# A change to a kernel

A Trainium2 kernel in raw Bass. Each change is traced through the code before it is run; then its result is given, and at the end why.

## The inputs

From the reference program:

~~~python
D_MODEL = 1024
BATCH = 1
SEQ = 1024
DEPTH = 2
DEC_BATCH = 1
DEC_SEQ = 32
PAST_LEN = 1024
CHUNK = 64
Q_BLOCK = 128
N_EVEN = (DEPTH + 1) // 2
N_ODD = DEPTH // 2
MLA_HEADS = 8
MLA_Q_LORA = 256
MLA_KV_LORA = 128
MLA_NOPE = 64
MLA_ROPE = 32
MLA_V = 64
ROPE_THETA = 10000.0
MLA_SCALE = (MLA_NOPE + MLA_ROPE) ** -0.5
SWA_HEADS = 8
SWA_KV_HEADS = 2
SWA_HD = 64
WINDOW = 128
WINDOW_CHUNKS = WINDOW // CHUNK
SWA_SCALE = SWA_HD ** -0.5
DSA_HEADS = 8
DSA_KV_HEADS = 2
DSA_HD = 128
IDX_HEADS = 8
IDX_DIM = 64
TOPK_MAX = 256
DSA_SCALE = DSA_HD ** -0.5
IDX_W_SCALE = (IDX_HEADS * IDX_DIM) ** -0.5
EVEN_IN = MLA_Q_LORA + MLA_KV_LORA + MLA_ROPE + (SWA_HEADS + 2 * SWA_KV_HEADS) * SWA_HD
EVEN_OUT = MLA_HEADS * MLA_V + SWA_HEADS * SWA_HD
ODD_IN = (DSA_HEADS + 2 * DSA_KV_HEADS) * DSA_HD + IDX_HEADS * IDX_DIM + IDX_DIM + IDX_HEADS
ODD_OUT = DSA_HEADS * DSA_HD
D_FF = 2816
CONV_W = 3
REL_BUCKETS = 32
REL_MAX_DIST = 1024
REL_HEADS = 8
LN_EPS = 1e-5
~~~

The reference program's inputs, by name, type and shape:

~~~text
x_prompt: float32 [1, 1024, 1024]
x_sample: float32 [1, 32, 1024]
cache_mla_latent: float32 [1, 1, 1024, 128]
cache_mla_kpe: float32 [1, 1, 1024, 32]
cache_swa_k: float32 [1, 1, 128, 2, 64]
cache_swa_v: float32 [1, 1, 128, 2, 64]
cache_dsa_k: float32 [1, 1, 1024, 2, 128]
cache_dsa_v: float32 [1, 1, 1024, 2, 128]
cache_dsa_idx_k: float32 [1, 1, 1024, 64]
state_ffn_conv: float32 [2, 1, 2, 5632]
c_prompt: float32 [1, 1024]
c_sample: float32 [1, 1024]
rel_bias: float32 [32, 8]
w_ada: float32 [2, 1024, 6144]
b_ada: float32 [2, 6144]
ln_mix_g: float32 [2, 1024]
ln_mix_b: float32 [2, 1024]
ln_ffn_g: float32 [2, 1024]
ln_ffn_b: float32 [2, 1024]
w_in_even: float32 [1, 1024, 1184]
g_q_lora: float32 [1, 256]
g_kv_lora: float32 [1, 128]
w_uq: float32 [1, 256, 768]
w_ukv: float32 [1, 128, 1024]
swa_sinks: float32 [1, 8]
w_out_even: float32 [1, 1024, 1024]
w_in_odd: float32 [1, 1024, 2120]
w_out_odd: float32 [1, 1024, 1024]
ffn_w_in: float32 [2, 1024, 5632]
ffn_conv_w: float32 [2, 3, 5632]
ffn_conv_b: float32 [2, 5632]
ffn_w_out: float32 [2, 2816, 1024]
~~~

## The kernel

This version passes the check below. Parts that the changes do not touch are left out, as marked.

~~~python
from contextlib import ExitStack, contextmanager
import numpy as np
import concourse.bass as bass
from concourse import mybir
F32 = mybir.dt.float32
F32R = mybir.dt.float32r
I32 = mybir.dt.int32
BF16 = mybir.dt.bfloat16
ALU = mybir.AluOpType
ACT = mybir.ActivationFunctionType
AX = mybir.AxisListType
P = 128
D = 1024
KT = D // P
TP, TS = 1024, 32
N = TP + TS
# ... lines 17 to 27 left out
HEADS = 8
# ... lines 29 to 38 left out
ODD_TILES = 15
VW = 256 + 8
SEQS = ((0, TP), (TP, N))
class Chain:
    def __init__(self, eng, sem):
        self.eng, self.sem, self.n, self.extra = eng, sem, 0, 0
    def link(self, ins, standing=None):
        self.issue(ins)
        self.wait(standing)
# ... lines 48 to 50 left out
    def wait(self, standing=None):
        self.eng.wait_ge(self.sem, self.extra + self.n)
        if standing:
            self.eng.sem_inc(standing, 1)
    @contextmanager
    def loop(self, rounds, per, first=0):
# ... lines 57 to 100 left out
def toeplitz(m, j0, width, rows=P):
    return bass.AP(m.biasd.tensor, REL_BASE - TP + j0,
                   [[REL_LEN - 1, rows], [P * REL_LEN, HEADS], [1, width]])
def down_stage(m, tag, wd, rhs, layer, part, ctx, restore=False):
# ... lines 105 to 112 left out
    S = {n: m.sem(f"down{tag}_{n}") for n in names}
# ... lines 114 to 116 left out
    with nc.Block() as block:
# ... lines 118 to 142 left out
        def _(act):
            for k in range(KT):
                nc.scalar.activation(xh[:, k], rhs[:, k], ACT.Copy).then_inc(S["x_hi"], 1)
            if restore:
                act.wait_ge(S["restored"], 16)
            for k in range(KT):
                nc.scalar.activation(m.xT[:, k], m.xT[:, k], ACT.Copy, scale=ALPHA).then_inc(S["scaled"], 1)
        @block.tensor
        def _(pe):
            def tiles(i, first):
                for u in range(2):
                    pe.wait_ge(S["w_lo"], i * 2 + (u + 1))
                    for t in range(NTOK):
                        bank, n = u * NTOK + t, 0
                        if not first:
                            pe.wait_ge(S["added"], i * BANKS + (bank - BANKS + 1))
# ... lines 159 to 170 left out
        def _(dve):
# ... lines 172 to 174 left out
            def tiles(i, last):
                for u in range(2):
                    for t in range(NTOK):
# ... lines 178 to 184 left out
                        ins.then_inc(S["added"], 1)
# ... lines 186 to 196 left out
def norm_stage(m, layer, part, split=None, final=False, ahead=()):
# ... lines 198 to 201 left out
    S = {n: m.sem(f"ln{tag}_{n}") for n in names}
    base = 48 * (layer + part) + 24 * (1 - part)
    SHARE = 4
    with ExitStack() as c:
        rs = m.sb("rs" + tag, [P, N], c)
        cols = [slice(t * NT, (t + 1) * NT) for t in range(NTOK)]
        with nc.Block() as block:
            @block.tensor
            def _(pe):
# ... lines 211 to 215 left out
                for t in range(NTOK):
# ... lines 217 to 220 left out
                    mm.then_inc(S["summed"], 1)
            @block.scalar
            def _(act):
# ... lines 224 to 230 left out
                for t in range(NTOK):
# ... lines 232 to 247 left out
                    if split:
                        act.wait_ge(S["h_act"], t + 1)
                        act.wait_ge(S["h_dve"], t + 1)
                        nc.scalar.activation(split[0][:, :, cols[t]], m.hT[:, :, cols[t]], ACT.Copy).then_inc(S["hi"], 1)
# ... lines 252 to 270 left out
            def _(dve):
# ... lines 272 to 276 left out
                def inverse(t):
                    dve.wait_ge(S["summed"], t + 1)
# ... lines 279 to 310 left out
def wait(eng, sem, value):
    if not isinstance(value, int) or value > 0:
        eng.wait_ge(sem, value)
# ... lines 314 to 342 left out
def ffn_stage(m, layer, hh, hl, ring, ctx):
# ... lines 344 to 359 left out
    S = {n: m.sem(f"ffn{layer}_{n}") for n in names}
    S["w_hi"] = w_hi
    def rounds(eng, kind, n, body, uniform):
        count = n if kind == "up" else KT // 2
        first = 0 if uniform else 1
# ... lines 365 to 371 left out
    with nc.Block() as block:
        @block.sync
        def _(sp):
            for kind, j, n, f, tiles, downs in plan.walk():
                def body(r):
                    for b in range(2):
# ... lines 378 to 380 left out
                        wait(sp, S["w_lo"], i - 1)
# ... lines 382 to 394 left out
        def _(pool):
# ... lines 396 to 403 left out
            for item in plan.walk():
                kind, j, n, f, tiles, downs = item
                def body(r):
# ... lines 407 to 418 left out
                    if kind == "up":
# ... lines 420 to 424 left out
                        wait(pool, S["convolved"], at)
                        wait(pool, S["kept"], at)
# ... lines 427 to 433 left out
        def _(pe):
# ... lines 435 to 454 left out
            for kind, j, n, f, tiles, downs in plan.walk():
                def body(r):
# ... lines 457 to 459 left out
                    for b in range(2):
                        i = tiles + 2 * r + b
                        pe.wait_ge(S["w_lo"], i + 1)
                        for t in range(NTOK):
                            bank = b * NTOK + t
                            cols = slice(t * NT, (t + 1) * NT)
                            first = isinstance(r, int) and r == 0
                            if kind == "up":
                                if first and downs and n > 1:
                                    wait(pe, S["added"], downs * KT * NTOK - UNITS + bank + 1)
                                else:
                                    wait(pe, S["u_moved"], (j + r) * UNITS + (bank + 1 - UNITS))
                                mm = product(bank, b, hh, hl, cols, range(KT), range(KT), KT)
                                mm.then_inc(S["u_ready"], 1)
                            else:
                                ups = plan.starts[f + 1] + 1 if f < 3 else FT
                                if first:
                                    if b == 0 and t == 0:
                                        pe.wait_ge(S["gated"], j + n)
                                    wait(pe, S["u_moved"], (ups - 1) * UNITS + bank + 1)
                                else:
                                    pe.wait_ge(S["added"], downs * (KT * NTOK) + r * UNITS + (bank + 1 - UNITS))
# ... lines 482 to 485 left out
        def _(act):
            for k in range(KT):
                nc.scalar.activation(m.xT[:, k], m.xT[:, k], ACT.Copy, scale=ALPHA).then_inc(S["scaled"], 1)
            act.wait_ge(S["zeroed"], 1)
            for kind, j, n, f, tiles, downs in plan.walk():
                if kind == "down":
                    continue
                def body(r):
# ... lines 494 to 503 left out
                    wait(act, S["gated"], at)
# ... lines 505 to 512 left out
        def _(dve):
# ... lines 514 to 522 left out
            for at_item, (kind, j, n, f, tiles, downs) in enumerate(items):
                count = n if kind == "up" else KT // 2
# ... lines 525 to 567 left out
                def down(r):
                    for b in range(2):
                        following(r, b)
                        for t in range(NTOK):
# ... lines 572 to 582 left out
                            ins.then_inc(S["added"], 1)
                if kind == "down" and downs == 0:
                    dve.wait_ge(S["scaled"], KT)
                if kind == "down" and downs:
                    dve.wait_ge(S["added"], downs * KT * NTOK)
# ... lines 588 to 603 left out
        self.nk = sum(t[1] for t in key_tiles)
# ... lines 605 to 609 left out
        self.groups = -(-len(key_tiles) // self.per)
        at, self.offsets = 0, []
        for col, size, v in key_tiles:
# ... lines 613 to 619 left out
        self.kb, self.col, self.score = kb, col, scratch[:, at:at + kb.nk]
# ... lines 621 to 623 left out
        self.rows = slice(0, kb.nq)
def attention_stage(m, tag, blocks, kind, q_of, k_of, v_of, dv, rows, out_tile, bias_w=0, bias_of=None,
# ... lines 626 to 628 left out
    sels = sels or {}
    names = ("q_staged", "s_ready", "max_ready", "p_ready", "t_ready", "t_moved", "o_ready", "o_moved",
             "inv_ready", "chain", "turns") + ("pchain", "pool_turns") * bool(bias_w)
    S = {n: m.sem(f"{tag}_{n}") for n in names}
# ... lines 633 to 635 left out
    with c:
# ... lines 637 to 646 left out
        for n, kb in enumerate(blocks):
# ... lines 648 to 662 left out
        def t_bank(p, t, u, g):
            first = t_group(p, t if isinstance(t, int) else 0, u)
            return p["kb"].t_banks[(first + g) % len(p["kb"].t_banks)]
        def slots(eng, p, slot, chain=None, per=0, peel=False):
            first = 1 if p["n"] == 0 or peel else 0
            if p["kb"].sample or unrolled:
                first = 3
# ... lines 670 to 684 left out
        def count(p, t, u):
# ... lines 686 to 688 left out
        def move(eng, p, t, u):
            kb, nq = p["kb"], p["kb"].nq
            if vector_moves:
                wait(eng, S["o_ready"], count(p, t, u) - 1)
# ... lines 693 to 704 left out
        def outputs_moved(eng, p, first):
            kb, nq = p["kb"], p["kb"].nq
            for g in range(OG):
                eng.wait_ge(S["t_ready"], first + g + 1)
# ... lines 709 to 712 left out
        with nc.Block() as block:
            @block.gpsimd
            def _(pool):
                chain = Chain(pool, S["pchain"]) if bias_w else None
                for p in plan:
# ... lines 718 to 720 left out
                    def body(t):
                        for u in range(2):
                            n = count(p, t, u)
                            wait(pool, S["s_ready"], n - 1)
                            if bias_w:
                                wait(pool, s_free, n - 1)
# ... lines 727 to 739 left out
                    first = 4 if kb.sample or unrolled else p["n"] == 0
                    for t in range(first):
                        body(t)
                    if first < 4:
                        with chain.loop(4, per, int(first)) if chain else pool.Fori(int(first), 4) as t:
                            body(t)
            @block.tensor
            def _(pe):
                def scores(p, t, u):
                    kb, n = p["kb"], count(p, t, u)
                    pe.wait_ge(S["q_staged"], n + 1)
                    wait(pe, s_free, n - 1)
                    s = kb.bank(ps, u)
                    for n0 in range(0, kb.nk, 512):
                        n1 = min(kb.nk, n0 + 512)
# ... lines 755 to 760 left out
                def transposes(p, t, u):
                    kb, nq = p["kb"], p["kb"].nq
                    pe.wait_ge(S["p_ready"], count(p, t, u) + 1)
                    for g in range(p["G"]):
                        wait(pe, S["t_moved"], t_group(p, t, u) + (g - len(kb.t_banks) + 1))
                        for j, (at, size, _) in enumerate(kb.offsets[g * kb.per:(g + 1) * kb.per]):
# ... lines 767 to 769 left out
                def values(p, t, u):
                    kb, nq, n = p["kb"], p["kb"].nq, count(p, t, u)
                    pe.wait_ge(S["t_moved"], t_group(p, t, u) + p["G"])
                    wait(pe, S["o_moved"], n if kb.wide else n - 1)
                    for j, (at, size, v) in enumerate(kb.offsets):
# ... lines 775 to 777 left out
                def outputs(p, first):
                    kb, nq = p["kb"], p["kb"].nq
                    pe.wait_ge(S["o_moved"], p["pair"] + 8)
                    for g in range(OG):
                        wait(pe, S["t_moved"], first + g - len(kb.t_banks) + 1)
                        bank = kb.t_banks[(first + g) % len(kb.t_banks)]
                        for j in range(min(4, OT - 4 * g)):
                            cols = slice((4 * g + j) * P, (4 * g + j + 1) * P)
# ... lines 786 to 804 left out
            def _(act):
                def exps(p, t, u):
                    kb, nq, n = p["kb"], p["kb"].nq, count(p, t, u)
                    act.wait_ge(S["max_ready"], n + 1)
                    wait(act, S["inv_ready"], n - 1)
                    if not bias_w:
                        prev = after(p, t, u, -2)
                        if prev:
                            wait(act, S["t_ready"], t_group(*prev) + prev[0]["G"])
                    src = prob[0:nq, u, 0:kb.nk] if bias_w else kb.bank(ps, u)
                    ins = nc.scalar.activation(prob[0:nq, u, 0:kb.nk], src, ACT.Exp, bias=stat[0:nq, u, 1:2],
                                               accum_out=stat[0:nq, u, 2:3])
# ... lines 817 to 820 left out
                def normed(p, t, u):
                    kb, nq, n = p["kb"], p["kb"].nq, count(p, t, u)
# ... lines 823 to 825 left out
                    nc.scalar.activation(osb[0:nq, p["n"] % 2, cols], ps[0:nq, kb.o_banks[u], 0:dv], ACT.Copy,
# ... lines 827 to 847 left out
            def _(dve):
                chain = Chain(dve, S["chain"])
                def maxima(p, t, u, meanwhile=None):
                    kb, nq, nk, n = p["kb"], p["kb"].nq, p["kb"].nk, count(p, t, u)
                    dve.wait_ge(S["s_ready"], n + 1)
                    s = kb.bank(ps, u)
                    wait(dve, S["p_ready"], n - 1)
                    if sink:
                        chain.issue(nc.vector.tensor_copy(stat[0:nq, u, 5:6], m.sinks[0:nq, bass.ds(t + 4 * u, 1)]))
                    if bias_w:
                        prev = after(p, t, u, -2)
                        if prev:
                            wait(dve, S["t_ready"], t_group(*prev) + prev[0]["G"])
                        dve.sem_inc(S["turns"], 1)
                        chain.issue(nc.vector.tensor_tensor_reduce(
                            out=prob[0:nq, u, 0:nk], in0=s, in1=bm[0:nq, u, 0:nk], scale=1.0,
                            scalar=stat[0:nq, u, 5:6] if sink else m.negs[0:nq],
                            op0=ALU.add, op1=ALU.max, accum_out=stat[0:nq, u, 0:1]))
                        if meanwhile:
                            inverse(*meanwhile)
                        chain.wait()
                        nc.vector.tensor_scalar(stat[0:nq, u, 1:2], stat[0:nq, u, 0:1], -1.0, None, ALU.mult) \
                            .then_inc(S["max_ready"], 1)
                    else:
                        if not kb.sample and not bias_added:
                            chain.link(nc.vector.memset(s[0:CHUNK, nk - CHUNK:nk], NEG))
# ... lines 874 to 879 left out
                def inverse(p, t, u):
                    nq, n = p["kb"].nq, count(p, t, u)
                    dve.wait_ge(S["p_ready"], n + 1)
                    wait(dve, S["o_moved"], n - 1)
                    if sink:
                        chain.link(nc.vector.tensor_tensor(stat[0:nq, u, 2:3], stat[0:nq, u, 2:3],
                                                           stat[0:nq, u, 4:5], ALU.add))
# ... lines 887 to 905 left out
def entry_stage(m, lat, kpe, cq, rope, qs, ks, vs, R):
    nc, d, ps = m.nc, m.d, m.ps
    with ExitStack() as c:
# ... lines 909 to 917 left out
        rows = m.sb("modrows", [P, 2, CW], c)
# ... lines 919 to 922 left out
        rel = m.sb("rel", [32, HEADS], c)
        onehot = rope[0:32].rearrange("p a n -> p (a n)")[:, 0:REL_LEN]
        relrow = kpe[0:HEADS, 0:REL_LEN]
# ... lines 926 to 930 left out
        S = {n: m.sem(n) for n in names}
# ... lines 932 to 952 left out
        assert chunks == CHUNKS
        with nc.Block() as block:
# ... lines 955 to 973 left out
            def _(act):
# ... lines 975 to 984 left out
                def chunk(n):
                    g, at = n // 2, slice(32 * (n % 2), 32 * (n % 2) + 2)
# ... lines 987 to 989 left out
                    nc.scalar.activation(rows[at, g % 2], ps[at, UB + n % 2], ACT.Copy).then_inc(S["rowed"], 1)
                def unit(q):
# ... lines 992 to 1005 left out
                    for to, src in pieces:
                        ins = nc.scalar.activation(to, src, ACT.Copy, scale=SWA_SCALE if name == "qs" else 1.0)
# ... lines 1008 to 1021 left out
            def _(pe):
                pe.wait_ge(S["rel_loaded"], 32)
                for q in range(3):
                    n0, n1 = q * 512, min(REL_LEN, (q + 1) * 512)
                    mm = nc.tensor.matmul(ps[0:HEADS, q, 0:n1 - n0], rel[:], onehot[:, n0:n1],
# ... lines 1027 to 1029 left out
                def chunk(n):
                    if n >= 2:
                        pe.wait_ge(S["rowed"], n - 1)
                    at = slice(32 * (n % 2), 32 * (n % 2) + 2)
# ... lines 1034 to 1081 left out
            def _(dve):
# ... lines 1083 to 1085 left out
                flat = ps[0:HEADS, 0:3, :].rearrange("p a b -> p (a b)")
                nc.vector.tensor_copy(relrow, flat[:, 0:REL_LEN]).then_inc(S["rel_ev"], 1)
                dve.wait_ge(S["par_loaded"], 16 * len(params))
                def turn(g):
# ... lines 1090 to 1092 left out
                    for q in range(2):
                        if g % 3 == 1:
                            ins = nc.vector.scalar_tensor_tensor(pick(m.mods)[:, q], src[:, q], 1.0, pick(bada)[:, q],
                                                                 ALU.add, ALU.add)
                        else:
                            ins = nc.vector.tensor_tensor(pick(m.mods)[:, q], src[:, q], pick(bada)[:, q], ALU.add)
                    ins.then_inc(S["mods_out"], 1)
                    if g == 1:
                        dve.wait_ge(S["mods_out"], 2)
                        dve.wait_ge(S["x_loaded"], 16)
                        for k in range(KT):
                            for s, (a, b) in enumerate(SEQS):
                                ins = nc.vector.tensor_scalar(m.hT[:, k, a:b], m.xT[:, k, a:b], m.mods[:, 8 + k, s:s + 1],
                                                              m.mods[:, k, s:s + 1], ALU.mult, ALU.add)
                            ins.then_inc(S["h_ready"], 1)
                def unit(q):
# ... lines 1109 to 1115 left out
                    if j == 0:
                        for s, c0, cn in segments(t):
                            to = t * NT + c0 if s == 0 else TP + PAST
                            src = slice(t * NT + c0, t * NT + c0 + cn)
                            ins = nc.vector.tensor_tensor(kpe[R, to:to + cn], ps[R, bank, c0:c0 + cn],
                                                          rope[R, 0, src], ALU.mult)
                    else:
                        src = slice(t * NT, (t + 1) * NT)
# ... lines 1124 to 1131 left out
                nc.vector.tensor_tensor(kpe[R, 0:TP], kpe[R, 0:TP], rot[R, 0:TP], ALU.add)
                new = kpe[R, TP + PAST:NKEYS]
                nc.vector.tensor_tensor(new, new, rot[R, TP:N], ALU.add)
def latent_norms(m, lat, kpe, cq, ks, vs, btile, R):
    nc, d, ps = m.nc, m.d, m.ps
    with ExitStack() as c:
        sq = m.sb("sqe", [P, 3, N], c)
        rs = m.sb("rse", [P, 2, N], c)
        S = {n: m.sem("ln_e_" + n) for n in ("squared", "summed", "chain", "inv", "root", "normed", "out", "bias_loaded")}
        with nc.Block() as block:
            @block.sync
            def _(sp):
# ... lines 1144 to 1150 left out
                for i, (to, src) in enumerate(outs):
# ... lines 1152 to 1164 left out
            def _(pe):
                for i, srcs in ((1, (2,)), (0, (0, 1))):
                    pe.wait_ge(S["squared"], 2 - i)
                    for t in range(NTOK):
                        for n, j in enumerate(srcs):
                            mm = nc.tensor.matmul(ps[:, i * NTOK + t, 0:NT], m.ones[:], sq[:, j, t * NT:(t + 1) * NT],
                                                  start=n == 0, stop=n == len(srcs) - 1)
                    mm.then_inc(S["summed"], 1)
            @block.vector
            def _(dve):
                chain = Chain(dve, S["chain"])
                chain.link(nc.vector.tensor_scalar(m.gq[:, 0:2], m.gq[:, 0:2], MLA_SCALE, None, ALU.mult))
                for i, factor in ((1, D / 128), (0, D / 256)):
                    dve.wait_ge(S["summed"], 2 - i)
                    for t in range(NTOK):
                        ins = nc.vector.tensor_scalar(rs[:, i, t * NT:(t + 1) * NT], ps[:, i * NTOK + t, 0:NT],
                                                      factor, RMS_EPS, ALU.mult, ALU.add)
# ... lines 1182 to 1194 left out
def even_mixer(m):
    d = m.d
    with ExitStack() as outer:
# ... lines 1198 to 1201 left out
        R = slice(64, 96)
        with ExitStack() as mid:
# ... lines 1204 to 1207 left out
            with ExitStack() as c:
                btile = m.sb("bswa", [P, HEADS, 256], c)
# ... lines 1210 to 1212 left out
                def rows(u):
                    return slice(64 * u, 64 * u + 64)
                def q_of(t, u, kb):
                    return row(qs[rows(u)], t)[:, kb.q0:kb.q0 + kb.nq]
                def bias_of(h, kb):
                    j0 = 0 if kb.sample or kb.nk == 256 else P
                    return row(btile[0:kb.nq], h)[:, j0:j0 + kb.nk]
# ... lines 1220 to 1223 left out
        with ExitStack() as c:
            q = m.sb("qmla", [96, HEADS, N], c)
            kT = m.sb("kmla", [96, HEADS, N], c)
            v = m.sb("vmla", [P, 9, 512], c)
            for part in range(2):
                with ExitStack() as cc:
                    rot = m.sb(f"rotq{part}", [P, 2, NT], cc)
                    wq = m.sb("wuq", [P, 2, HEADS, P], cc) if part == 0 else None
# ... lines 1232 to 1237 left out
                attention_stage(m, f"mla{part}", blocks, "mla",
# ... lines 1239 to 1241 left out
                                64, lambda u: slice(0, 96), 0, osb=cq)
    with ExitStack() as c:
        down_stage(m, "e", d["woe"], m.hT, 0, 0, c)
def mla_up(m, part, q, kT, v, wq, wkv, cq, lat, kpe, rope, rot, R):
    nc, ps, d = m.nc, m.ps, m.d
    names = ("w_loaded", "q_ready", "q_moved", "q_rot", "chain", "k_ready", "k_moved")
    S = {n: m.sem(f"up{part}_{n}") for n in names}
    l0, nk = (0, TP) if part == 0 else (TP, N)
    chunks = [(a, min(nk, a + 512)) for a in range(0, nk, 512)]
    vt = 8 if part == 0 else 9
    nunits = HEADS * NTOK if part == 0 else 0
    kunits = HEADS * len(chunks)
    with nc.Block() as block:
# ... lines 1255 to 1260 left out
        def _(pe):
            pe.wait_ge(S["w_loaded"], 32 if part == 0 else 16)
            def query(n):
                h, t = divmod(n, NTOK)
                cols = slice(t * NT, (t + 1) * NT)
# ... lines 1266 to 1268 left out
                for j, (r, w0, w1) in enumerate(((slice(0, 96), 0, 96), (R, 96, 128))):
# ... lines 1270 to 1273 left out
            def key(n):
# ... lines 1275 to 1282 left out
                else:
                    i = n - kunits
                    rows = min(P, nk - i * P)
# ... lines 1286 to 1294 left out
        def _(act):
            def query(n):
# ... lines 1297 to 1299 left out
                nc.scalar.activation(q[0:64, h, t * NT:(t + 1) * NT], ps[0:64, 2 * (n % 2), 0:NT], ACT.Copy) \
                    .then_inc(S["q_moved"], 1)
            def key(n):
                act.wait_ge(S["k_ready"], n + 1)
                bank = 4 + n % 4
                if n < kunits:
                    h, ci = divmod(n, len(chunks))
                    a, b = chunks[ci]
                    ins = nc.scalar.activation(kT[0:64, h, a:b], ps[0:64, bank, 0:b - a], ACT.Copy)
                else:
                    i = n - kunits
                    rows = min(P, nk - i * P)
                    ins = nc.scalar.activation(v[0:rows, i], ps[0:rows, bank, :], ACT.Copy)
# ... lines 1313 to 1319 left out
        def _(pool):
            nc.gpsimd.tensor_copy(kT[R, :, 0:nk], spread(kpe[R, l0:l0 + nk], HEADS))
        @block.vector
        def _(dve):
            chain = Chain(dve, S["chain"])
            for n in range(nunits):
                h, t = divmod(n, NTOK)
                cols = slice(t * NT, (t + 1) * NT)
# ... lines 1328 to 1330 left out
                nc.vector.tensor_tensor(q[R, h, cols], rot[R, 0], rot[R, 1], ALU.add).then_inc(S["q_rot"], 1)
                dve.wait_ge(S["q_rot"], n + 1)
def odd_mixer(m):
    nc, d = m.nc, m.d
    with ExitStack() as outer:
        qd = m.sb("qd", [P, HEADS, N], outer)
        with ExitStack() as inner:
# ... lines 1338 to 1343 left out
            sels, at = [], 0
            for kb in prompt + [sample]:
                if kb.nk > TOPK:
                    sels.append(Selection(kb, len(sels), at, scratch))
                    at += kb.nk
            spare = scratch[:, at:]
            with ExitStack() as c:
                ki = m.sb("ki", [P, NKEYS], c)
                qi = m.sb("qi", [P, 4, N], c)
                wi = m.sb("wi", [P, 9, HEADS], c)
# ... lines 1354 to 1362 left out
                odd_tiles(m, hh, hl, qd, kd, ki, qi, v, wi, sels, spare)
            btile = m.sb("bdsa", [P, HEADS, N], inner)
            for part in range(2):
                with ExitStack() as c:
# ... lines 1367 to 1372 left out
                    with nc.Block() as block:
# ... lines 1374 to 1377 left out
                        if part == 1:
                            @block.scalar
                            def _(act):
                                act.dma_start(keys[:, :, 0:PAST], d["c_dsak"]).then_inc(cl, 16)
                                act.dma_start(values[:, 0:8], d["c_dsav"]).then_inc(cl, 16)
                                nc.scalar.activation(keys[:, :, PAST:N], kd[:, :, TP:N], ACT.Copy)
                                nc.scalar.activation(values[0:TS, 8], v[0:TS, 8], ACT.Copy)
                                act.wait_ge(cl, 32)
                    attention_stage(m, f"dsa{part}", prompt if part == 0 else [sample], "dsa",
# ... lines 1387 to 1389 left out
                                    P, lambda u: slice(0, P), 0, bias_w=TP if part == 0 else N,
                                    bias_of=lambda h, kb: row(btile[0:kb.nq], h)[:, (0 if kb.sample else 7 * P - kb.q0):][:, 0:kb.nk],
                                    sels={n + 2: s for n, s in enumerate(sels[:-1])} if part == 0 else {0: sels[-1]},
                                    out=qd, unrolled=True)
        down_stage(m, "o", d["woo"], qd, 1, 0, outer, restore=True)
def odd_values(m, h, wv, loaded, v, wi):
    nc, ps = m.nc, m.ps
    ready, moved = m.sem("v_ready"), m.sem("v_moved")
    with nc.Block() as block:
# ... lines 1399 to 1410 left out
        def _(act):
            for i in range(9):
                rows = P if i < 8 else TS
                act.wait_ge(ready, i + 1)
                nc.scalar.activation(v[0:rows, i], ps[0:rows, i % 4, 0:256], ACT.Copy).then_inc(moved, 1)
                nc.scalar.activation(wi[0:rows, i], ps[0:rows, i % 4, 256:VW], ACT.Copy, scale=IDX_W_SCALE) \
                    .then_inc(moved, 1)
ODD_ORDER = (10, 11, 12, 13, 14, 8, 9, 0, 1, 2, 3, 4, 5, 6, 7)
INDEX_TILES = 5
OWN_BANKS = 4
# ... lines 1421 to 1434 stand in the diff
        raw = m.sb("wo_raw", [P, 2, KT, P], c)
        wh = m.sb("wo_hi", [P, 2, KT, P], c, F32R)
# ... lines 1437 to 1446 stand in the diff
            return past + (h // 2 + 1) * 2 * len(s.chunks) - (h % 2 == 0)
        with nc.Block() as block:
            @block.sync
            def _(sp):
                for i, j in enumerate(ODD_ORDER):
                    if i >= 2:
                        sp.wait_ge(S["w_lo"], i - 1)
                    sp.dma_start(raw[:, i % 2], d["wo"][j]).then_inc(loaded[i % 2], 16)
                    if i == 1:
                        sp.dma_start(m.xsave, m.xT[:]).then_inc(S["x_saved"], 16)
                sp.wait_ge(S["moved"], NTOK * ODD_TILES)
                outs = [(d["dsakT"], kd[:]), (d["idxT"][:, 0:TP], ki[0:64, 0:TP]),
                        (d["idxT"][:, TP:N], ki[0:64, TP + PAST:NKEYS]),
                        (d["dsav"][:, 0:8], v[:, 0:8]), (d["dsav"][0:TS, 8], v[0:TS, 8])]
                for to, src in outs:
                    sp.dma_start(to, src).then_inc(S["out"], 16)
# ... lines 1463 to 1473 stand in the diff
                    pe.wait_ge(S["w_lo"], i + 1)
                    for t in range(NTOK):
                        n = NTOK * i + t
                        if n >= OWN_BANKS:
                            pe.wait_ge(S["moved"], n - OWN_BANKS + 1)
                        for k in range(KT):
                            for q, (w, x) in enumerate(((wh, hh), (wh, hl), (wlo, hh))):
                                mm = nc.tensor.matmul(ps[:, n % OWN_BANKS, 0:NT], w[:, i % 2, k],
                                                      x[:, k, t * NT:(t + 1) * NT],
                                                      start=k == q == 0, stop=k == KT - 1 and q == 2)
                        mm.then_inc(S["ready"], 1)
                def index_scores():
                    pe.wait_ge(S["moved"], NTOK * INDEX_TILES)
                    pe.wait_ge(S["c_loaded"], 32)
                    for g, (s, pair, a, b, par) in enumerate(units):
                        if g >= 4:
                            pe.wait_ge(S["i_moved"], g - 3)
                        r, k0, q0, nq = slice(64 * par, 64 * par + 64), s.kb.tiles[0][0], s.kb.q0, s.kb.nq
                        nc.tensor.matmul(ps[0:nq, OWN_BANKS + g % 4, 0:b - a], qi[r, pair, q0:q0 + nq],
                                         ki[r, k0 + a:k0 + b], start=True, stop=True).then_inc(S["i_ready"], 1)
                for i in range(ODD_TILES):
                    if i == INDEX_TILES:
# ... lines 1496 to 1498 left out
            def _(act):
                for to in (ki[0:64, TP:TP + PAST], ki[64:P, TP:TP + PAST]):
                    act.dma_start(to, d["c_idx"]).then_inc(S["c_loaded"], 16)
                def tile(i):
                    j = ODD_ORDER[i]
                    for t in range(NTOK):
                        n = NTOK * i + t
                        act.wait_ge(S["ready"], n + 1)
                        cols = slice(t * NT, (t + 1) * NT)
                        if j != 10:
                            to = qd[:, j, cols] if j < 8 else kd[:, j - 8, cols] if j < 10 else qi[:, j - 11, cols]
                            pieces = [(to, 0, NT)]
                        else:
                            pieces = [(ki[:, t * NT + c0:t * NT + c0 + cn] if s == 0 else ki[:, TP + PAST:NKEYS], c0, cn)
                                      for s, c0, cn in segments(t)]
                        for to, c0, cn in pieces:
                            ins = nc.scalar.activation(to, ps[:, n % OWN_BANKS, c0:c0 + cn], ACT.Copy,
                                                       scale=DSA_SCALE if j < 8 else 1.0)
                        ins.then_inc(S["moved"], 1)
                def index_relu():
                    act.wait_ge(S["x_saved"], 16)
                    for g, (s, pair, a, b, par) in enumerate(units):
                        act.wait_ge(S["i_ready"], g + 1)
                        heads = s.col * HEADS + 2 * pair + par
                        if a == 0 and heads >= 2:
# ... lines 1524 to 1533 stand in the diff
                def low(i):
                    dve.wait_ge(S["w_hi"], i + 1)
                    nc.vector.tensor_tensor(wlo[:, i % 2], raw[:, i % 2], wh[:, i % 2].bitcast(F32), ALU.subtract) \
                        .then_inc(S["w_lo"], 1)
                def sums(s):
                    for h in range(HEADS):
                        heads = s.col * HEADS + h
                        dve.wait_ge(S["i_moved"], through(s, h))
                        w = wi[s.rows, s.kb.q0 // P, h:h + 1]
                        src = relu[h % 2][s.rows, 0:s.kb.nk]
                        if h == 0:
                            ins = nc.vector.tensor_scalar(s.score[s.rows], src, w, None, ALU.mult)
                        else:
                            dve.wait_ge(S["summed"], heads)
                            ins = nc.vector.scalar_tensor_tensor(s.score[s.rows], src, w, s.score[s.rows],
                                                                 ALU.mult, ALU.add)
                        ins.then_inc(S["summed"], 1)
                    if not s.kb.sample:
                        dve.wait_ge(S["summed"], (s.col + 1) * HEADS)
                        chain.issue(nc.vector.memset(s.score[0:CHUNK, s.kb.nk - CHUNK:s.kb.nk], NEG))
                def at_least(s, level, n):
                    if n >= 2:
                        dve.wait_ge(S["counted"], n - 1)
# ... lines 1557 to 1566 stand in the diff
                    chain.wait()
                    if bit == 31:
                        chain.issue(nc.vector.tensor_scalar(prefix, kept, SIGN, None, ALU.bitwise_and))
                        yield
                        chain.issue(nc.vector.tensor_scalar(flip, kept, -1, SIGN, ALU.bitwise_xor, ALU.bitwise_or))
                    else:
                        chain.issue(nc.vector.tensor_tensor(prefix, prefix, kept, ALU.bitwise_or))
                    yield
                    chain.wait()
                    if bit:
                        ins = nc.vector.scalar_tensor_tensor(level, prefix, 1 << (bit - 1), flip,
                                                             ALU.bitwise_or, ALU.bitwise_xor)
                    else:
                        ins = nc.vector.tensor_tensor(level, prefix, flip, ALU.bitwise_xor)
                    ins.then_inc(S["narrowed"], 1)
# ... lines 1582 to 1605 stand in the diff
                    for s in sels:
                        dve.wait_ge(S["counted"], n - 1)
                        nc.vector.tensor_scalar(junk[n % 2][s.rows, 0:s.kb.nk], s.score[s.rows], level_of(s), None,
                                                ALU.is_gt, ALU.add, accum_out=find.count[s.rows, s.col:s.col + 1]) \
                            .then_inc(S["counted"], 1)
                        n += 1
                    dve.wait_ge(S["counted"], n)
                    chain.link(nc.vector.tensor_scalar(find.count[:], find.count[:], -1.0, float(TOPK), ALU.mult, ALU.add))
                    for s in sels:
                        e, r = equal[s.rows, 0:s.kb.nk], rank[s.rows, 0:s.kb.nk]
                        room = find.count[s.rows, s.col:s.col + 1]
                        chain.link(nc.vector.tensor_scalar(e, s.score[s.rows], level_of(s), None, ALU.is_equal))
                        chain.link(nc.vector.tensor_tensor_scan(r, e, e, 0.0, ALU.add, ALU.max))
                        chain.link(nc.vector.scalar_tensor_tensor(e, r, room, e, ALU.is_le, ALU.mult))
                        chain.link(nc.vector.scalar_tensor_tensor(s.score[s.rows], s.score[s.rows], level_of(s), e,
                                                                  ALU.is_le, ALU.subtract))
                        chain.link(nc.vector.tensor_scalar(s.score[s.rows], s.score[s.rows], NEG, None, ALU.mult))
                chain.issue(nc.vector.memset(find.count[:], 0.0))
                for i in range(INDEX_TILES + 2):
# ... lines 1625 to 1631 stand in the diff
        hh = m.sb(f"hh{layer}", [P, KT, N], c, F32R)
        hl = m.sb(f"hl{layer}", [P, KT, N], c, F32R)
        raw = m.sb(f"wraw{layer}", [P, 2, KT, P], c)
        wh = m.sb(f"wh{layer}", [P, 2, KT, P], c, F32R)
        wlo = m.sb(f"wlo{layer}", [P, 2, KT, P], c, F32R)
        m.recycle()
        loaded, w_hi = [m.sem(f"w{layer}_loaded{b}") for b in range(2)], m.sem(f"w{layer}_hi")
        with ExitStack() as scratch:
# ... lines 1640 to 1678 left out
    rows, cols = w.shape
# ... lines 1680 to 1682 left out
def kernel(**inputs):
# ... lines 1684 to 1694 left out
    a["sinks"] = np.broadcast_to(i["swa_sinks"][0], (P, HEADS))
# ... lines 1696 to 1698 left out
    cols = np.concatenate([np.arange(384), np.arange(928, 1056), qs, np.arange(1056, 1184), kr, np.roll(kr, 16)])
    a["we"] = i["w_in_even"][0][:, cols].reshape(KT, P, EVEN_W).transpose(1, 0, 2)
    uq = i["w_uq"][0].reshape(2, P, HEADS, 96)
    a["wuq"] = np.concatenate([uq, np.roll(uq[..., 64:], 16, axis=-1)], axis=-1).transpose(1, 0, 2, 3)
    ukv = i["w_ukv"][0].reshape(P, HEADS, 2, 64)
    a["wukv"] = ukv.transpose(0, 2, 1, 3).reshape(P, 2, 512)
    a["woe"] = tiles_of(i["w_out_even"][0], slice(None))
    cols = np.concatenate([np.arange(1280), np.arange(2048, 2112), np.arange(2048, 2112), np.arange(1536, 2048)])
    a["wo"] = tiles_of(i["w_in_odd"][0], cols)
    a["wov"] = i["w_in_odd"][0][:, np.r_[1280:1536, 2112:2120]].reshape(KT, P, VW).transpose(1, 0, 2)
    a["woo"] = tiles_of(i["w_out_odd"][0], slice(None))
    wfi = np.stack([tiles_of(i["ffn_w_in"][l], slice(None)) for l in range(2)])
    a["wfi"] = wfi.reshape(2, 2, FT, P, KT, P).transpose(0, 2, 3, 1, 4, 5)
    a["wfo"] = np.stack([tiles_of(i["ffn_w_out"][l], slice(None)) for l in range(2)])
# ... lines 1713 to 1741 left out
    both = [slice(0, TP), slice(TP, N)]
    group = [[lat[s][None, None], kpe[s][None, None], swak[n], swav[n], dk[s][None, None], dv[s][None, None],
              di[s][None, None], cv[n]] for n, s in enumerate(both)]
    return tuple(np.ascontiguousarray(x) for x in [y[both[0]][None], y[both[1]][None], *group[0], *group[1]])
~~~

## The check

Each version is built for the chip and then run in the instruction-level simulator with its race detector on. The run must end, and the outputs must be finite and agree with the reference within bounds. A version can fail by a data race, a semaphore race, a deadlock, NaN or inf, wrong values, a read of memory that it has not written, or a refusal by the build. The simulator fills memory that was never written with NaN and refuses most reads of bytes that still belong to an earlier tile.

## Change 1, to the kernel above

~~~diff
--- before.py
+++ after.py
@@ -1421,14 +1421,16 @@
 class Search:
     def __init__(self, m, sels, ctx):
         n = len(sels)
-        self.cut = n // 2
         self.prefix = m.sb("sel_prefix", [P, n], ctx, I32)
         self.flip = m.sb("sel_flip", [P, n], ctx, I32)
         self.kept = m.sb("sel_kept", [P, n], ctx, I32)
         self.level = m.sb("sel_level", [P, n], ctx, I32)
         self.count = m.sb("sel_count", [P, n], ctx)
-        self.groups = [sels[:self.cut], sels[self.cut:]]
-        self.cols = [slice(0, self.cut), slice(self.cut, n)]
+        ends = ((0, 3), (3, 5), (5, n))
+        self.groups = [sels[x:y] for x, y in ends]
+        self.cols = [slice(x, y) for x, y in ends]
+STEPS = 32
+CAST_STEP = 3
 def odd_tiles(m, hh, hl, qd, kd, ki, qi, v, wi, sels, spare):
     nc, ps, d = m.nc, m.ps, m.d
     with ExitStack() as c:
@@ -1437,10 +1439,11 @@
         wlo = m.sb("wo_lo", [P, 2, KT, P], c, F32R)
         find = Search(m, sels, c)
         S = {n: m.sem("o_" + n) for n in ("w_hi", "w_lo", "ready", "moved", "c_loaded", "out", "x_saved",
-                                          "i_ready", "i_moved", "summed", "chain", "counted", "narrowed")}
+                                          "i_ready", "i_moved", "summed", "chain", "counted", "narrowed", "scored", "compared", "added")}
         loaded = [m.sem(f"wo_loaded{u}") for u in range(2)]
         relu = [spare[:, u * N:(u + 1) * N] for u in range(2)]
         junk = [spare[:, 2 * N:3 * N].bitcast(BF16)[:, u * N:(u + 1) * N] for u in range(2)]
+        flags = [relu[0].bitcast(BF16)[:, u * N:(u + 1) * N] for u in range(2)]
         units = [(s, pair, a, b, par) for s in sels for pair in range(HEADS // 2) for a, b in s.chunks for par in range(2)]
         def through(s, h):
             past = sum(HEADS * len(o.chunks) for o in sels[:s.col])
@@ -1463,11 +1466,29 @@
                 sp.wait_ge(S["out"], 16 * len(outs))
             @block.gpsimd
             def _(pool):
-                for i in range(ODD_TILES):
+                def cast(i):
                     pool.wait_ge(loaded[i % 2], 16 * (i // 2 + 1))
                     if i >= 2:
                         pool.wait_ge(S["ready"], NTOK * (i - 1))
                     nc.gpsimd.tensor_copy(wh[:, i % 2], raw[:, i % 2]).then_inc(S["w_hi"], 1)
+                def compare(step):
+                    for u, s in enumerate(find.groups[2]):
+                        if step == 0:
+                            pool.wait_ge(S["scored"], 1)
+                        else:
+                            pool.wait_ge(S["narrowed"], 3 * step)
+                            pool.wait_ge(S["added"], 2 * (step - 1) + u + 1)
+                        level = find.level[s.rows, s.col:s.col + 1].bitcast(F32) if step else 0.0
+                        nc.gpsimd.tensor_scalar(flags[u][s.rows, 0:s.kb.nk], s.score[s.rows], level, None, ALU.is_ge) \
+                            .then_inc(S["compared"], 1)
+                late = INDEX_TILES + 2
+                for i in range(late):
+                    cast(i)
+                for step in range(STEPS):
+                    compare(step)
+                    if step >= CAST_STEP and (step - CAST_STEP) % 2 == 0 and late < ODD_TILES:
+                        cast(late)
+                        late += 1
             @block.tensor
             def _(pe):
                 def tile(i):
@@ -1524,10 +1545,24 @@
                             act.wait_ge(S["summed"], heads - 1)
                         nc.scalar.activation(relu[par][s.rows, a:b], ps[s.rows, OWN_BANKS + g % 4, 0:b - a], ACT.Relu) \
                             .then_inc(S["i_moved"], 1)
-                for i in range(ODD_TILES):
-                    if i == INDEX_TILES:
-                        index_relu()
+                def add(step):
+                    for u, s in enumerate(find.groups[2]):
+                        act.wait_ge(S["compared"], 2 * step + u + 1)
+                        if step:
+                            act.wait_ge(S["narrowed"], 3 * step)
+                        f = flags[u][s.rows, 0:s.kb.nk]
+                        nc.scalar.activation(f, f, ACT.Copy, accum_out=find.count[s.rows, s.col:s.col + 1]) \
+                            .then_inc(S["added"], 1)
+                for i in range(INDEX_TILES):
                     tile(i)
+                index_relu()
+                late = INDEX_TILES
+                for step in range(STEPS):
+                    add(step)
+                    if step % 2 and late < ODD_TILES:
+                        tile(late)
+                        late += 1
+                assert late == ODD_TILES
             @block.vector
             def _(dve):
                 chain = Chain(dve, S["chain"])
@@ -1557,10 +1592,10 @@
                     nc.vector.tensor_scalar(junk[n % 2][s.rows, 0:s.kb.nk], s.score[s.rows], level, None,
                                             ALU.is_ge, ALU.add, accum_out=find.count[s.rows, s.col:s.col + 1]) \
                         .then_inc(S["counted"], 1)
-                def narrow(g, bit, counted):
+                def narrow(g, bit, counted, signal):
                     cols = find.cols[g]
                     kept, prefix, flip, level = (x[:, cols] for x in (find.kept, find.prefix, find.flip, find.level))
-                    dve.wait_ge(S["counted"], counted)
+                    dve.wait_ge(signal, counted)
                     chain.issue(nc.vector.tensor_scalar(kept, find.count[:, cols], float(TOPK),
                                                         -1.0 if bit == 31 else float(1 << bit), ALU.is_ge, ALU.mult))
                     yield
@@ -1582,24 +1617,35 @@
                 def level_of(s):
                     return find.level[s.rows, s.col:s.col + 1].bitcast(F32)
                 def search():
-                    n, due, late = 0, iter(()), INDEX_TILES + 2
+                    n, late = 0, INDEX_TILES + 2
+                    second = third = iter(())
                     for bit in range(31, -1, -1):
-                        for g, group in enumerate(find.groups):
-                            if bit < 31:
-                                dve.wait_ge(S["narrowed"], 2 * (31 - bit) - 1 + g)
+                        step = 31 - bit
+                        first = iter(())
+                        for g, group in enumerate(find.groups[:2]):
+                            if step:
+                                dve.wait_ge(S["narrowed"], 3 * (step - 1) + (1, 3)[g])
                             for s in group:
-                                at_least(s, level_of(s) if bit < 31 else 0.0, n)
+                                at_least(s, level_of(s) if step else 0.0, n)
                                 n += 1
-                                next(due, None)
-                            for _ in due:
+                                next(first if g else second, None)
+                                if g == 0:
+                                    next(third, None)
+                            for _ in first if g else second:
                                 pass
-                            due = narrow(g, bit, n)
-                        if bit % 2 == 0 and late < ODD_TILES:
+                            for _ in third if g == 0 else ():
+                                pass
+                            if g == 0:
+                                first = narrow(0, bit, n, S["counted"])
+                        second = narrow(1, bit, n, S["counted"])
+                        third = narrow(2, bit, 2 * (step + 1), S["added"])
+                        if step >= CAST_STEP + 1 and (step - CAST_STEP) % 2 and late < ODD_TILES:
                             low(late)
                             late += 1
-                    for _ in due:
-                        pass
-                    dve.wait_ge(S["narrowed"], 64)
+                    for rest in (second, third):
+                        for _ in rest:
+                            pass
+                    dve.wait_ge(S["narrowed"], 3 * STEPS)
                     return n
                 def masks(n):
                     equal, rank = relu[1], relu[0]
@@ -1625,7 +1671,7 @@
                     low(i)
                 for s in sels:
                     sums(s)
-                chain.wait()
+                chain.wait(S["scored"])
                 masks(search())
 def ffn_with_norms(m, layer):
     with ExitStack() as c:
~~~

### Trace

**Step 1. Hunks in order.**
- `Search`: two groups become three, `ends = ((0, 3), (3, 5), (5, n))`. `STEPS = 32` and `CAST_STEP = 3` are added.
- `odd_tiles` setup: semaphores `scored`, `compared`, `added`; `flags` is a BF16 view of `relu[0]`.
- GpSimd: `cast` becomes a function, `compare(step)` is added, and late casts interleave with it.
- ScalarE: `add(step)` sums the flags into `find.count`; late tiles interleave with it.
- `narrow`: takes its semaphore as `signal`.
- `search`: three generators, `narrowed` counts 3 per step, final wait 96.
- Tail: `chain.wait()` becomes `chain.wait(S["scored"])`.

**Step 2. Group sizes.** A selection exists where `kb.nk > TOPK`, and `for kb in prompt + [sample]` puts the sample last. `sels={n + 2: s for n, s in enumerate(sels[:-1])}` with eight 128-row prompt blocks gives prompt blocks 2 to 7, so n = 7. The groups are 0–2, 3–4 and 5–6. Group 2 is the last prompt block (u = 0) and the sample (u = 1). The two `flags` slots suffice: each is N BF16 elements, and N words of `relu[0]` hold 2N of them. The sample has at most 1056 keys, so it fits.

**Step 3. `narrowed` on VectorE.** Does each wait name the right increment?
- Step 0: group 0 is counted; group 1 is counted while `first` runs, and `first` is drained, giving `narrowed` = 1. `second` and `third` are created.
- Step 1: the wait is 3·0+1 = 1. Three turns advance `second` and `third`. Bit 31 has three yields, so the drains finish them in order: 2, then 3. Group 1 waits for 3. Then `first` gives 4.
- Middle, step 10: the wait is 28, which is group 0 of step 9. A later bit has two yields, so the third turn finishes `second` (29) and then `third` (30). Group 1 waits for 30.
- Last: after step 31 `first` has given 94; the drain gives 95 and 96, and 96 is waited for.

All increments come from VectorE in one order. The counts agree.

**Step 4. The three-engine cycle.** Can it lock? `compare(0)` needs only `scored`. `add(0)` needs `compared` 1 and 2 and gives `added` 2. In step 1 `third` waits for `added` 2 and yields `narrowed` 3, which `compare(1)` and `add(1)` need. At step 10, `compare` needs `narrowed` 30, produced after `added` 20, which comes from `add(9)`. The last `third` waits for `added` 64. No cycle.

**Step 5. Late tiles.** Casts occur at steps 3, 5, …, 17 for tiles 7 to 14. `low` occurs at steps 4, 6, …, 18 for the same tiles. ScalarE drains tiles 5 to 14 at steps 1, 3, …, 19. `cast(9)` at step 7 waits for `ready` 24, which is tile 7. That tile needs `low(7)` from step 4, and bank releases up to `moved` 20, inside tile 6, drained at step 3. `cast(14)` at step 17 needs tile 12: `low(12)` at step 14, tile 11 drained at step 13. Every dependency points backward, so this interleaving runs.

**Step 6. Reuse of `flags`, `count` and `level`.** Is a flag slot rewritten too early? `compare` waits for `added` 2·(step−1)+u+1, the addition from that slot. `add` waits for `narrowed` 3·step before overwriting the two columns that `third` read. `third` writes `level` only after `added`, which follows `compared`, so Pool has finished reading. `rank = relu[0]` is written after `narrowed` 96, hence after `added` 64. These accesses are ordered.

**Step 7. Operands.** Pool reads and writes SBUF only. `level` is bitcast to F32. ScalarE's in-place BF16 copy has an F32 `accum_out`; counts up to 1056 are exact there. Unwritten rows of `count` are covered by `memset(find.count[:], 0.0)`, which precedes `scored` through the chain. No illegal operand shows.

**Step 8. `relu[0]` before the first compare.** Could VectorE still be reading it for the sample? The sample's last even head is h = 6, and h = 7 begins with `dve.wait_ge(S["summed"], heads)`, heads = 6·8+7 = 55, so h = 6 has completed before the sequencer goes on. h = 7 reads `relu[1]`. Safe.

**Step 9. The sample's score.** What does `scored` cover? `chain.wait` does `self.eng.wait_ge(self.sem, self.extra + self.n)` and then `self.eng.sem_inc(standing, 1)`. The chain counts the `count` memset and the causal memsets of the six prompt selections, under `if not s.kb.sample`. For the sample, `sums` ends at h = 7: `scalar_tensor_tensor(s.score[s.rows], ...)` followed by `ins.then_inc(S["summed"], 1)`. That makes `summed` 56. The wait on 56 does not exist: VectorE's only further wait on `summed` is inside the non-sample branch. The chain value was reached with the last prompt block's memset, before or independently of the sample's final sum.

So the VectorE sequencer passes `chain.wait`, executes `sem_inc(scored)` and goes on while the h = 7 instruction may still be writing. The Trainium skill's PSUM page says that a semaphore increment executed on the sequencer waits only for earlier engine instructions to be dispatched, and so is not a completion signal.

Pool's `compare(0)` at u = 1 does only `pool.wait_ge(S["scored"], 1)` and then reads `s.score[s.rows]` of the sample, the bytes that the h = 7 sum writes. No other wait of Pool reaches `summed` 56 or a later VectorE completion: `counted` is not waited for by Pool, and `narrowed` is waited for only from step 1.

**Step 10. Does u = 0 shield it?** Pool's u = 0 comparison of 1024 keys runs first and takes time, but time is not an ordering edge, and u = 0 depends on no completion of the sample's sum. Its own bytes are covered: the prompt block's memset is in the chain. In the earlier arrangement VectorE read the sample itself, after other comparisons whose `counted` waits followed the sum on its own queue. Moving the read to Pool removed that protection.

**Step 11. Weighing.** Counting, interleaving, slot reuse and operands trace cleanly. The one open access is the write of the sample's score by the last head's sum on VectorE against Pool's first comparison of it; `scored` does not vouch for that write. On most timings the value would probably be right, so a race report is likelier than wrong numbers. The forecast is a data race, with the remaining doubt being whether the detector takes the bare `sem_inc` as following completion of earlier VectorE work.

Verdict before the run: it fails with a data race (chance of passing: 22 in 100).

### Result

The version failed with a data race.

~~~text
RaceCondition: Single-core race (core 0)
READ(t_xT) without proper synchronization with prior op WRITE(t_xT) which is DVE instruction #1581, but this READ is only synchronized with DVE instructions through #1580.
Prior Instruction I-16915 : DVE TensorScalarPtr wait:S[o_summed]>=55 out=[dt.float32@t_xT_set+4224:[[8448, 32], [1, 1056]]] in=[dt.float32@t_xT_set+6336:[[8448, 32], [1, 1056]], dt.float32@t_wi_set+71:[[72, 32], [1, 1]], dt.float32@t_xT_set+4224:[[8448, 32], [1, 1056]]] op0=AluOpType.mult reverse0=False op1=AluOpType.add reverse1=False apply_transpose=False is_tensor_scalar_addr=False is_scalar_tensor_tensor=True is_tensor_tensor_scan=False negate_second_output=False  update:S[o_summed]++1
Current Instruction I-14623 :  PL TensorScalarPtr wait:S[o_scored]>=1 out=[dt.bfloat16@t_xT_set+11616:[[16896, 32], [1, 1056]]] in=[dt.float32@t_xT_set+4224:[[8448, 32], [1, 1056]], 0] op0=AluOpType.is_ge reverse0=False op1=AluOpType.bypass reverse1=False apply_transpose=False is_tensor_scalar_addr=False is_scalar_tensor_tensor=False is_tensor_tensor_scan=False negate_second_output=False  update:S[o_compared]++1
~~~

## Trying a fix

Step 9 found it: DVE #1581, the sample's h = 7 sum at t_xT_set+4224, waits for o_summed 55 and makes 56; Pool's read waits only for o_scored 1, covering DVE through #1580. VectorE must wait for 56 before that increment, covering both Pool comparisons.

~~~diff
--- before.py
+++ after.py
@@ -1672,4 +1672,5 @@
                 for s in sels:
                     sums(s)
+                dve.wait_ge(S["summed"], len(sels) * HEADS)
                 chain.wait(S["scored"])
                 masks(search())
~~~

Seven selections of eight heads make `summed` exactly 56, all from VectorE and all issued before the new wait, so it cannot lock. `scored` then follows the sample's last write as well as the chained memsets. No space or other count changes. Step 4's cycle and step 6's reuse of `flags`, `count` and `level` recount cleanly; the remaining risk is a later fault in the three-engine loop, which the run stopped too early to exercise. Chance of passing: 88 in 100.

The patched version passed the check.

The run confirms the cause and the wait for 56: no race is left, and the three-engine loop ends with agreeing outputs; the patched version was not run on a chip. The patch cures the fault. It also orders Pool's u = 0 comparison, which reads no sample score, after the sample's last sum. A wait for `summed` 56 in `compare(0)` at u = 1 is another place, and would leave the u = 0 comparison without that order; it was not run.

## Why change 1 failed

The deciding rule, from the Trainium skill's PSUM page, is that a sequencer increment is no completion signal for earlier engine work that its engine has neither waited for nor drained. In the passing kernel VectorE itself compared the sample seventh, n = 6, after `dve.wait_ge(S["counted"], n - 1)` saw the fifth comparison, a later VectorE instruction than the sum. A chip could compare stale sample scores, though the u = 0 comparison gives the sum some time; not run.

The trace in hindsight. Step 9 decided it, and step 10 rightly refused time as an order. The counts of steps 3 to 5 hold when recounted, and the patched version ran them to the end; step 5's counts take `NTOK` as 3, a value set in lines left out. Step 2 rests on inferred prompt blocks, but the message's offsets agree: 384+512+640+768+896+1024 = 4224 is the sample's start, and 11616 is the u = 1 flag slot. The result settles step 11's doubt whether the bare `sem_inc` would count as following the sum: it did not. Step 11's remark that values would usually be right is a guess, not run.

To carry over. When a read moves to another engine behind a bare sequencer `sem_inc`, list which completions the preceding wait really covers, including the last item that skips the counted branch, here the sample without its causal memset.
